# A change to a kernel

A Trainium2 kernel in raw Bass. Each change is traced through the code before it is run; then its result is given, and at the end why.

## The inputs

From the reference program:

~~~python
D_MODEL = 2048
BATCH = 1
SEQ = 256
DEPTH = 1
CHUNK = 64
Q_BLOCK = 128
ROPE_THETA = 500000.0
ROPE_FRACTION = 4
NORM_EPS = 1e-6
ATTN_HEAD_DIM = 128
ATTN_WIDTH = D_MODEL // 2
ATTN_HEADS = ATTN_WIDTH // ATTN_HEAD_DIM
ATTN_KV_HEADS = max(1, ATTN_HEADS // 4)
KV_WIDTH = ATTN_KV_HEADS * ATTN_HEAD_DIM
IDX_HEADS = 8
IDX_HEAD_DIM = 64
TOPK_MAX = 256
RWKV_HEAD_DIM = 64
RWKV_WIDTH = D_MODEL - ATTN_WIDTH
RWKV_HEADS = RWKV_WIDTH // RWKV_HEAD_DIM
DECAY_LORA = 64
ICLR_LORA = 64
GATE_LORA = 64
GN_EPS = 64e-5
MIX_WIDTH = ATTN_WIDTH + RWKV_WIDTH
D_FF = 5632
PROJ_SPLITS = (ATTN_WIDTH, KV_WIDTH, KV_WIDTH,
               IDX_HEADS * IDX_HEAD_DIM, IDX_HEAD_DIM, IDX_HEADS,
               RWKV_WIDTH, RWKV_WIDTH, RWKV_WIDTH,
               DECAY_LORA, ICLR_LORA, GATE_LORA)
PROJ_WIDTH = sum(PROJ_SPLITS)
kernel_name = 'hymba_dsa_rwkv7_macaron_block'
~~~

The reference program's inputs, by name, type and shape:

~~~text
x: float32 [1, 256, 2048]
ffn1_norm: float32 [1, 2048]
ffn1_w_gate: float32 [1, 2048, 5632]
ffn1_w_up: float32 [1, 2048, 5632]
ffn1_w_down: float32 [1, 5632, 2048]
mix_norm: float32 [1, 2048]
w_in: float32 [1, 2048, 5384]
w_out: float32 [1, 2048, 2048]
rwkv_mu_r: float32 [1, 1024]
rwkv_mu_k: float32 [1, 1024]
rwkv_mu_v: float32 [1, 1024]
rwkv_mu_w: float32 [1, 64]
rwkv_mu_a: float32 [1, 64]
rwkv_mu_g: float32 [1, 64]
rwkv_w0: float32 [1, 1024]
rwkv_w2: float32 [1, 64, 1024]
rwkv_a0: float32 [1, 1024]
rwkv_a2: float32 [1, 64, 1024]
rwkv_g2: float32 [1, 64, 1024]
rwkv_k_k: float32 [1, 1024]
rwkv_k_a: float32 [1, 1024]
rwkv_r_k: float32 [1, 16, 64]
rwkv_gn_gain: float32 [1, 1024]
rwkv_gn_bias: float32 [1, 1024]
ffn2_norm: float32 [1, 2048]
ffn2_w_gate: float32 [1, 2048, 5632]
ffn2_w_up: float32 [1, 2048, 5632]
ffn2_w_down: float32 [1, 5632, 2048]
final_norm: float32 [2048]
~~~

## The kernel

This version passes the check below. Parts that the changes do not touch are left out, as marked.

~~~python
from contextlib import ExitStack
import numpy as np
import concourse.bass as bass
from concourse import mybir
F32 = mybir.dt.float32
F32R = mybir.dt.float32r
ALU = mybir.AluOpType
ACT = mybir.ActivationFunctionType
AX = mybir.AxisListType
P = 128
D = 2048
S = 256
TB = S // P
F = 5632
COLS = 512
KD = D // P
# ... lines 17 to 19 left out
RW = 1024
NT = RW // P
SLOTS = 4
KT = 2
GD = KD // KT
GF = KF // KT
FC = F // COLS
DC = D // COLS
# ... lines 28 to 56 left out
        half = rot // 2
# ... lines 58 to 72 left out
def build(nc, a, out):
    with ExitStack() as ctx:
# ... lines 75 to 84 left out
        arena = sb("arena", [P, 11 * UNIT // 4])
        xh = sb("xh", [P, KD, S], F32R)
        xl = sb("xl", [P, KD, S], F32R)
# ... lines 88 to 92 left out
        ident = consts[:, 0:128]
# ... lines 94 to 106 left out
        rstd = ss[:, :, 2:4]
        stage = sb("stage", [P, 2, TB, COLS])
        silu, act = stage[:, 0], stage[:, 1]
# ... lines 110 to 113 left out
        def at(name, shape, where, unit=0, plus=0, dt=F32):
            return nc.alloc_sbuf_tensor_at(name, shape, dt, offset=address[where.name] + unit * UNIT + plus)
        KB = 1024
        fgain = consts[:, 768:768 + D]
        hh = at("hh", [P, KF, S], arena, dt=F32R)
        hl = at("hl", [P, KF, S], arena, plus=KF * S * 4, dt=F32R)
# ... lines 120 to 136 left out
        rows_of = at("rows_of", [P, TB, P], arena, 5, 4 * KB)
# ... lines 138 to 140 left out
        akv = at("akv", [P, TB, RW], arena, 5)
# ... lines 142 to 147 left out
        states = (at("state0", [P, NT, C], arena, 7), at("state1", [P, NT, C], arena, 7, 2 * KB))
        sa = at("sa", [P, RW], arena, 7, 4 * KB)
        hstat = at("hstat", [P, 3, S], arena, 8)
        b_tok = at("b_tok", [P, TB, RW], arena, 8)
        lora_g = at("lora_g", [P, RW], arena, 8, 4 * KB)
        nsys = at("nsys", [P, 1024], arena, 9)
        tinv = at("tinv", [P, 1024], arena, 9, 4 * KB)
        t_plain = at("t_plain", [P, 2 * RH, 32], arena, 9)
        xm = at("xm", [P, 2 * RH, 32], arena, 9, 4 * KB)
# ... lines 157 to 159 left out
        top8 = at("top8", [P, 8], arena, 10, 2 * KB)
        top = [at(f"top{i}", [P, 3 * AH], arena, 10, 2 * KB + 64 + 96 * i) for i in range(TB)]
        packed = at("packed", [P, 2, S], arena, 10, 3 * KB)
        rk = (at("rk0", [P, 4, S], arena, 10), at("rk1", [P, 4, S], stage))
        rk_hi = at("rk_hi", [P, NT, S], arena, 9, dt=F32R)
        rk_lo = (at("rk_lo0", [P, 4, S], arena, 10, dt=F32R), at("rk_lo1", [P, 4, S], stage, dt=F32R))
        lora_gs = at("lora_gs", [P, 1, S], arena, 10, 5 * KB)
        lora_wa = at("lora_wa", [P, 1, S], arena, 10, 6 * KB)
        kr = at("kr", [P, 2, S], arena, 10, 6 * KB)
# ... lines 169 to 174 stand in the diff
        att = ((at("att00", [P, 4, P], arena, 0), at("att01", [P, 4, S], arena, 0, 2 * KB)),
               (at("att10", [P, 4, P], xh), at("att11", [P, 4, S], xh, plus=2 * KB)))
        prob_t = ((at("prob_t00", [P, 1, 4, P], arena, 2), at("prob_t01", [P, 2, 4, P], arena, 2, 2 * KB)),
                  (at("prob_t10", [P, 1, 4, P], xl), at("prob_t11", [P, 2, 4, P], xl, plus=2 * KB)))
        mix_hi_at = (at("mix_hi0", [P, NT, S], arena, 5, dt=F32R), at("mix_hi1", [P, NT, S], arena, 6, dt=F32R))
        mix_lo_at = (at("mix_lo0", [P, NT, S], arena, 7, dt=F32R), at("mix_lo1", [P, NT, S], arena, 8, dt=F32R))
        xq = [(at(f"xq{c}", [P, TB, COLS], arena, (1, 3, 4)[c]), at(f"xr{c}", [P, 1024], arena, (1, 3, 4)[c], 4 * KB))
# ... lines 182 to 195 left out
        psA = pb("psA", [P, TB, COLS])
        psB = pb("psB", [P, TB, COLS])
        psT = pb("psT", [P, 2 * COLS])
        psM = pb("psM", [P, 2 * COLS])
        pA, pB = (ps[:, :, :].rearrange("p b c -> p (b c)") for ps in (psA, psB))
        pT, pM = psT[:, :], psM[:, :]
        PER = 2 * GD
        m0 = FC * PER + DC * GF
# ... lines 204 to 206 left out
        group_used = sem("group_used")
# ... lines 208 to 240 left out
        in_read = sem("in_read")
# ... lines 242 to 255 left out
        def load_group(sp, src, base, n, per, j, ncol=COLS):
# ... lines 257 to 262 left out
        def split_hi(base, n, per, j, ncol=COLS):
# ... lines 264 to 267 left out
            if not (isinstance(n, int) and g + n * per < SLOTS):
                nc.scalar.wait_ge(group_used, n * per + g - SLOTS + 1)
            nc.scalar.copy(whi[:, slot, :, 0:ncol], raw[:, slot, :, 0:ncol]).then_inc(hi_ready, 1)
        def split_lo(base, n, per, j, ncol=COLS):
# ... lines 272 to 274 left out
            if not (isinstance(n, int) and g + n * per < SLOTS):
                nc.vector.wait_ge(group_used, n * per + g - SLOTS + 1)
            nc.vector.tensor_tensor(wlo[:, slot, :, 0:ncol], raw[:, slot, :, 0:ncol],
                                    whi[:, slot, :, 0:ncol].bitcast(F32), ALU.subtract).then_inc(lo_ready, 1)
        def wait_group(base, n, per, j):
            nc.tensor.wait_ge(lo_ready, n * per + base + j + 1)
        def project_tokens(ps, h, l, base, n, per, j, k0, first, last, ncol=COLS, between=None):
            wait_group(base, n, per, j)
            slot = (base + j) % SLOTS
            for t in range(KT):
                if t and between:
                    between()
                for tb in range(TB):
                    tok = slice(tb * P, tb * P + P)
                    for p, (lhs, rhs) in enumerate(((h, whi), (h, wlo), (l, whi))):
                        mm = nc.tensor.matmul(ps[:, tb, 0:ncol], lhs[:, k0 + t, tok], rhs[:, slot, t, 0:ncol],
                                              start=(first and t == 0 and p == 0),
                                              stop=(last and t == KT - 1 and p == 2))
            mm.then_inc(group_used, 1)
# ... lines 294 to 319 left out
        def inverse_dve(f):
            nc.vector.wait_ge(root_ready, f + 1)
            nc.vector.reciprocal(rstd[:, f, :], ss[:, f, 0:2]).then_inc(norm_step, 1)
# ... lines 323 to 331 left out
        def turn_x_quads(f, c):
# ... lines 333 to 336 left out
            into = xq_tiles(f, c)[0].rearrange("p b c -> p (b c)").rearrange("p (q h m j) -> p h m q j", q=4, m=4, h=TB)
# ... lines 338 to 475 left out
        def ffn_act(f, base, first_act):
            def silu_gate(n):
                nc.scalar.wait_ge(group_used, n * PER + (base + GD))
# ... lines 479 to 517 left out
        def ffn_dve(f, base, first_dve):
            def gate_up(n):
                nc.vector.wait_ge(silu_ready, n + (f * FC + 1))
                nc.vector.wait_ge(group_used, n * PER + (base + PER))
                if not (isinstance(n, int) and n == 0 and f == 0):
                    nc.vector.wait_ge(hl_ready, n + f * FC)
                for tb in range(TB):
                    last = nc.vector.scalar_tensor_tensor(act[:, tb, :], psB[:, tb, :], rstd[:, 2 * f, tb:tb + 1],
# ... lines 526 to 532 left out
            def turned_lo(n):
                nc.vector.wait_ge(hh_ready, n + (f * FC + 1))
                for tb in range(TB):
                    last = nc.vector.tensor_tensor(turned_tokens(hl, n, tb), landed[:, tb],
# ... lines 537 to 572 left out
        def add_down(f, down, c):
            nc.vector.wait_ge(group_used, down + (c + 1) * GF)
# ... lines 575 to 585 left out
        def turn_params():
            nc.tensor.wait_ge(const_landed, 16 * (6 + len(_CHANNELS)))
            nc.tensor.transpose(psM[:, 0:P], prow[:, :], ident)
            nc.tensor.transpose(psM[:, P:P + 2], prow2[:, :], ident[0:2, 0:2]).then_inc(params_turned, 1)
# ... lines 590 to 593 left out
        def ffn_pe(f, base):
            def chunk(n, first):
                if not first:
                    nc.tensor.wait_ge(silu_ready, n + f * FC)
                for j in range(GD):
                    if first and j % 2 == 0:
# ... lines 600 to 603 left out
                        elif j == 2:
# ... lines 605 to 610 left out
                    project_tokens(psA, xh, xl, base, n, PER, j, j * KT, j == 0, j == GD - 1,
# ... lines 612 to 614 left out
                elif f == 0:
                    turn_params()
                for j in range(GD):
                    project_tokens(psB, xh, xl, base, n, PER, GD + j, j * KT, j == 0, j == GD - 1)
# ... lines 619 to 622 left out
            down = base + FC * PER
            nc.tensor.wait_ge(silu_ready, (f + 1) * FC)
            nc.tensor.wait_ge(hl_ready, (f + 1) * FC - 1)
            for c in range(DC):
# ... lines 627 to 630 left out
                for j in range(GF):
                    if c == 0 and j == (KF - 4) // KT:
                        nc.tensor.wait_ge(hl_ready, (f + 1) * FC)
                    project_tokens((psA, psB)[c % 2], hh, hl, down, 0, 0, c * GF + j, j * KT,
# ... lines 635 to 638 left out
        KI, WI, LORA = 0, 64, 72
        SMALL = LORA + 192
        NCH = 11
        in_col = [None] + [rkv_col + i * COLS for i in (2, 3, 4, 5, 0, 1)] + [AW + 2 * KVW, AW, 0, COLS]
# ... lines 643 to 648 stand in the diff
                     + [(2, 1, j) for j in (2, 3)] + [(2, 0, j) for j in range(4)]
                     + [(3, part, j) for part in (1, 0) for j in range(4)])
        out_psum = (psA, psB, psM[:, :].rearrange("p (b c) -> p b c", b=TB), psB)
        def in_rows(k0, lo, hi):
            return rows(a["w_in"], k0)[:, :, lo:hi]
        def load_small(sp):
            sp.dma_start(consts[:, P:], a["consts"][:, P:]).then_inc(tables_landed, 16)
            for j in range(GD):
                g = m0 + j
# ... lines 658 to 660 left out
                for at, lo, hi in ((KI, ki_col, rkv_col), (LORA, lora_col, lora_col + 192)):
                    sp.dma_start(raw[:, slot, :, at:at + hi - lo], in_rows(j * KT, lo, hi))\
# ... lines 663 to 666 left out
        def load_in(sp, g0, g1):
            for g in range(g0, g1):
                c, j = g // GD, g % GD
                load_group(sp, in_rows(j * KT, in_col[c], in_col[c] + COLS), m0 + c * GD, 0, 0, j)
        def load_out(sp, g0, g1):
            for g in range(g0, g1):
                if g in (24, 26):
                    xq_store(sp, 2, (24, 26).index(g))
                if g in (27, 29):
                    xq_load(sp, 2, (27, 29).index(g))
                c, part, j = out_order[g]
                load_group(sp, rows(a["w_out"], (4 * part + j) * KT)[:, :, c * COLS:(c + 1) * COLS], w0_out, 0, 0, g)
# ... lines 679 to 681 left out
        def reload_x(sp):
            sp.wait_ge(x_stored, 16 * DC)
            full(sp, "ys", NCHUNK - 1)
            for c in range(DC):
                sp.dma_start(x[:, :, c * COLS:(c + 1) * COLS], x_dram[c]).then_inc(x_back, 16)
        def load_gate(queue):
            full(queue, "st", 2)
# ... lines 689 to 698 left out
        def mix_pool(pool):
            full(pool, "kn", 0)
            stored(pool, "kn", 0)
# ... lines 702 to 705 left out
        def project_channels(ps, cts, base, n, per, j, k0, first, last):
            slot = (base + j) % SLOTS
            for i, ct in enumerate(cts):
                for t in range(KT):
                    for p, (w, h) in enumerate(((whi, xh), (wlo, xh), (whi, xl))):
                        mm = nc.tensor.matmul(ps[:, i * S:(i + 1) * S], w[:, slot, t, ct * P:(ct + 1) * P],
                                              h[:, k0 + t, :], start=(first and t == 0 and p == 0 and i % 2 == 0),
                                              stop=(last and t == KT - 1 and p == 2), skip_group_check=True)
            return mm
        def project_small_tokens(ps, at, step, col, width, base, j, k0, first, last):
            slot = (base + j) % SLOTS
            for t in range(KT):
                for tb in range(TB):
                    tok = slice(tb * P, tb * P + P)
                    for p, (h, w) in enumerate(((xh, whi), (xh, wlo), (xl, whi))):
                        mm = nc.tensor.matmul(ps[:, at + tb * step:at + tb * step + width], h[:, k0 + t, tok],
                                              w[:, slot, t, col:col + width],
                                              start=(first and t == 0 and p == 0 and tb == 0),
                                              stop=(last and t == KT - 1 and p == 2), skip_group_check=True)
            return mm
        def win_small():
            for j in range(GD):
# ... lines 728 to 731 left out
                project_tokens(psA, xh, xl, m0, 0, 0, j, j * KT, j == 0, j == GD - 1, SMALL)
        def spread_scale():
            T.wait_ge(rows_ready, 3)
            ps = fill("scale", 0)
            for tb in range(TB):
                mm = T.matmul(ps[:, tb * P:(tb + 1) * P], rows_of[:, tb, :], ident, start=True, stop=True)
            filled(mm)
        def turn_small():
            T.wait_ge(in_read, 1)
            ps = fill("small", 0)
            for i, (lo, n) in enumerate(((0, P), (P, P), (2 * P, 64))):
                for tb in range(TB):
                    mm = T.transpose(ps[0:n, i * S + tb * P:i * S + tb * P + P], small_tok[:, tb, lo:lo + n], ident)
            filled(mm)
        def small_act():
            ps = full(A, "small", 0)
            A.copy(lora_wa[:, 0, :], ps[:, S:2 * S])
            A.copy(lora_gs[0:64, 0, :], ps[0:64, 2 * S:3 * S])
            aread(A.copy(qi[:, 4, :], ps[:, 0:S]), "small", 0)
        def win_groups(g0, g1):
            for g in range(g0, g1):
                c, j = g // GD, g % GD
                base = m0 + c * GD
                if c >= 2 and j == 0:
                    nc.tensor.wait_ge(in_read, c - 1)
                wait_group(base, 0, 0, j)
# ... lines 758 to 763 stand in the diff
                mm.then_inc(group_used, 1)
        def turned(ps, i):
            return ps[32 * i:32 * i + 32, :].rearrange("p (a j) -> p j a", j=32)
        def tiles(ps):
            return ps[:, :].rearrange("p (t s) -> p t s", s=S)
        def small_out():
            nc.scalar.wait_ge(group_used, m0 + GD)
            rstd_ready(nc.scalar, 1)
            nc.scalar.wait_ge(rows_ready, 1)
            for tb in range(TB):
                row = rstd[:, 1, tb:tb + 1]
                nc.scalar.activation(small_tok[:, tb, 0:64], psA[:, tb, KI:KI + 64], ACT.Copy, scale=row)
                nc.scalar.activation(small_tok[:, tb, 64:128], psA[:, tb, KI:KI + 64], ACT.Copy, scale=row)
                nc.scalar.activation(small_tok[:, tb, 128:320], psA[:, tb, LORA:LORA + 192], ACT.Copy, scale=row)
                last = nc.scalar.activation(widx[:, tb, :], psA[:, tb, WI:WI + IDX_HEADS], ACT.Copy,
                                            scale=widx_scale[:, tb:tb + 1])
            last.then_inc(in_read, 1)
# ... lines 781 to 793 stand in the diff
        def values_out():
            ps = (pA, pB)[KV_COL % 2]
            A.wait_ge(group_used, m0 + (KV_COL + 1) * GD)
            A.wait_ge(in_read, KV_COL)
            for tb in range(TB):
                if tb == TB - 1:
                    need(A, "kr_out")
                last = A.activation(vals[:, tb, :], tiles(ps)[:, 2 + tb, :], ACT.Copy, scale=rstd[:, 1, tb:tb + 1])
            last.then_inc(in_read, 1)
        def index_out():
            A.wait_ge(group_used, m0 + 8 * GD)
            A.wait_ge(in_read, 7)
            full(A, "bonus", 1)
            A.copy(qi[:, 0:4, :], tiles(pB)).then_inc(in_read, 1)
        def q_out(c):
            half = c - KV_COL - 1
            ps = (pA, pB)[c % 2]
            A.wait_ge(group_used, m0 + (c + 1) * GD)
            A.wait_ge(in_read, c)
            if half == 0:
                need(A, "k_roped")
                full(A, "m2", 0)
            for h in range(4):
                last = A.copy(packed[32 * h:32 * h + 32, 0, :], tiles(ps)[0:32, h, :])
            done(last, f"q_packed{half}")
            A.copy(q[:, 4 * half:4 * half + 4, :], tiles(ps)).then_inc(in_read, 1)
        def q_back(half):
            need(A, f"q{half}_roped")
            A.wait_ge(in_read, KV_COL + 2 + half)
            for h in range(4):
                last = A.copy(q[0:32, 4 * half + h, :], packed[32 * h:32 * h + 32, 0, :])
# ... lines 825 to 834 stand in the diff
                  ("ys", 2, T_), ("idx", 0, M_), ("ys", 3, T_), ("idx", 1, T_), ("idx", 2, M_), ("idx", 3, T_), ("mean", 0, M_),
                  ("mean", 1, T_), ("var", 0, M_), ("vb", 0, M_), ("vb", 1, T_), ("g", 0, M_),
                  ("g", 1, M_), ("qk", 0, T_), ("qk", 1, T_), ("pt", 0, M_), ("pt", 1, T_), ("qk", 2, M_), ("pv", 0, T_),
                  ("qk", 3, M_), ("pt", 2, T_), ("pt", 3, M_), ("pv", 1, T_)]
        pair = {(name, i): ps for name, i, ps in rounds}
        number = {(name, i): n for n, (name, i, ps) in enumerate(rounds)}
        before = {name: sum(pair[other] == pair[name] and number[other] < number[name] for other in number)
                  for name in number}
        def fill(name, i):
            if before[name, i]:
                nc.tensor.wait_ge(round_read[pair[name, i]], before[name, i])
            return PAIRS[pair[name, i]]
        def filled(mm):
            mm.then_inc(round_full, 1)
        def full(eng, name, i):
            eng.wait_ge(round_full, number[name, i] + 1)
            return PAIRS[pair[name, i]]
        def read(ins, name, i):
            ins.then_inc(round_read[pair[name, i]], 1)
        def stored(eng, name, i):
            eng.wait_ge(round_read[pair[name, i]], before[name, i] + 1)
        steps = {name: sem("done_" + name) for name in (
            "temp_zero", "shift1", "shift2", "shift3", "shift4", "shift5", "shift6", "k0", "k1", "v0", "v1", "r0", "r1",
# ... lines 858 to 874 left out
        def need(eng, name):
            eng.wait_ge(steps[name], 1)
# ... lines 877 to 881 left out
        V, A, T = nc.vector, nc.scalar, nc.tensor
# ... lines 883 to 887 left out
        def vread(ins, name, i):
            read(ins, name, i)
            stored(nc.vector, name, i)
# ... lines 891 to 893 left out
        def aread(ins, name, i):
            read(ins, name, i)
            stored(nc.scalar, name, i)
# ... lines 897 to 976 left out
        def shares_act(gr, tb):
            n = 2 * gr + tb
            need(A, f"recip{n}")
            for h in range(4):
                g = 2 * AH + 4 * gr + h
                last = A.activation(att[gr][tb][:, h, :], att[gr][tb][:, h, :], ACT.Copy, scale=top[tb][:, g:g + 1])
            done(last, f"shares{n}")
        def turned_probabilities_act(gr, tb):
            n = 2 * gr + tb
            ps = full(A, "pt", n)
# ... lines 987 to 992 left out
        def attended_hi(gr):
            full(A, "pv", gr)
            adone(A.copy(by_block(mix_hi_at[0][:, 4 * gr:4 * gr + 4, :]), attended(gr)), f"att_hi{gr}")
        def attended_lo(gr):
# ... lines 997 to 999 left out
            vread(step, "pv", gr)
        def logits_pe(gr, tb):
            nk = (tb + 1) * P
            ps = fill("qk", 2 * gr + tb)
# ... lines 1004 to 1006 left out
            filled(mm)
        def turn_probabilities_pe(gr, tb):
            n = 2 * gr + tb
            need(T, f"shares{n}")
            ps = fill("pt", n)
            for i in range(1 + tb):
                for h in range(4):
                    at = (4 * i + h) * P
                    mm = T.transpose(ps[:, at:at + P], att[gr][tb][:, h, i * P:(i + 1) * P], ident)
            filled(mm)
        def attend_pe(gr):
            ps = fill("pv", gr)
            for tb in range(TB):
                stored(T, "pt", 2 * gr + tb)
# ... lines 1021 to 1024 left out
            filled(mm)
        def col(name, t):
            c = 3 * KD + NT * _CHANNELS.index("rwkv_" + name) + t
            return pcol[:, c:c + 1]
        def cols(name):
            c = 3 * KD + NT * _CHANNELS.index("rwkv_" + name)
# ... lines 1031 to 1033 left out
        def lerp(arr, t0, n, tag, mus, rows_=P):
# ... lines 1035 to 1038 left out
            for t in range(n):
                last = V.scalar_tensor_tensor(part[:, t, :], diff[:, t, :], mus(t0 + t), part[:, t, :],
                                              ALU.mult, ALU.add)
            vdone(last, tag)
        def shifted(c):
            arr, name = ((k, "k"), (v, "v"), (r, "r"))[(c - 1) // 2]
            return arr, name, 4 * ((c - 1) % 2)
# ... lines 1046 to 1052 stand in the diff
        def lerp_dve(c):
            arr, name, t0 = shifted(c)
            need(V, f"shift{c}")
            m = NT * ("r", "k", "v").index(name) + t0
            for t in range(4):
                last = V.scalar_tensor_tensor(arr[:, t0 + t, :], arr[:, t0 + t, :], mu1[:, m + t:m + t + 1],
                                              temp[:, t, :], ALU.mult, ALU.add)
            vdone(last, f"{name}{(c - 1) % 2}")
        def mask_dve(name, i, dst, m):
            ps = full(V, name, i)
            vread(tt(dst[:, RH * i:RH * i + RH, :], ps[:, :].rearrange("p (j a) -> p j a", a=C),
                     mask2[:, m * C:(m + 1) * C].unsqueeze(1).to_broadcast([P, RH, C]), ALU.mult), name, i)
        def turn_system():
            for i in range(2):
                stored(V, "b0", i)
# ... lines 1068 to 1099 left out
        def scan_sa(c):
            half, blk = c % 2, c // 2
            hp = slice(64 * half, 64 * half + 64)
            ps = full(V, "sa", c)
            vread(tt(sa[hp, :], sa0[hp, blk, :], ps[hp, :], ALU.add), "sa", c)
        def scan_state(c):
            ps = full(V, "st", c)
# ... lines 1107 to 1109 left out
            if c == 0:
                vread(tt(new[:, :, :], s3, ends, ALU.mult), "st", 0)
            else:
                vread(tt(new[:, :, :], old[:, :, :], s3, ALU.add), "st", c)
                vdone(tt(new[:, :, :], new[:, :, :], ends, ALU.mult), f"state{c}")
        def scan_y(c):
# ... lines 1116 to 1118 left out
            vread(tt(yc, yc, ps[:, 0:COLS].rearrange("p (t s) -> p t s", s=C), ALU.add), "ys", c)
        def win_dve():
            def splits(g0, g1):
                for g in range(g0, g1):
                    split_lo(m0, 0, 0, g, SMALL if g < GD else COLS)
            splits(GD + 1, 14)
            stored(V, "small", 0)
            lerp(lora_wa, 0, 1, "lora_wa", lambda t: pcol2[:, 0:1])
            lerp(lora_gs, 0, 1, "lora_g", lambda t: pcol2[0:64, 1:2], 64)
            vdone(V.memset(temp[:, 0:4, 0:1], 0.0), "temp_zero")
            vdone(V.tensor_scalar(mu1[:, :], pcol[:, 3 * KD:3 * KD + 3 * NT], -1.0, 1.0, ALU.mult, ALU.add), "mu1")
# ... lines 1130 to 1138 stand in the diff
                    last = V.tensor_tensor_scan(lsum[:, t, :], keep, sw[:, t, :], 0.0, ALU.mult, ALU.add)
# ... lines 1140 to 1145 stand in the diff
            for t in range(NT):
                last = V.tensor_scalar(kmul[:, t, :], iclr[:, t, :], col("k_a", t), ka1[:, t:t + 1],
                                       ALU.mult, ALU.add)
            vdone(last, "kmul")
            splits(24, 27)
            in_out(2)
# ... lines 1152 to 1154 left out
            lerp_dve(2)
# ... lines 1156 to 1160 left out
            ps = full(V, "kn", 0)
            vread(V.tensor_scalar(hstat[:, 0, :], ps[:, 0:S], 1e-24, None, ALU.max), "kn", 0)
# ... lines 1163 to 1168 left out
            for i in range(2):
                ps = full(V, "kb", i)
                vread(V.scalar_tensor_tensor(kk[:, 4 * i:4 * i + 4, :], kk[:, 4 * i:4 * i + 4, :], -1.0, tiles(ps),
                                             ALU.mult, ALU.mult), "kb", i)
# ... lines 1173 to 1177 left out
            in_out(3)
            splits(38, 40)
            lerp_dve(3)
            splits(40, 42)
            turn_system()
            splits(42, 43)
# ... lines 1184 to 1192 stand in the diff
            splits(46, 47)
            substitute(3, 5)
            splits(47, 48)
            substitute(5, 7)
            splits(48, 49)
            substitute(7, 9)
            splits(49, 50)
            substitute(9, 11)
# ... lines 1201 to 1213 stand in the diff
            splits(56, 57)
            substitute(23, 26)
            splits(57, 58)
            substitute(26, 31)
            turn_plain()
            splits(58, 59)
            turn_diagonal()
            in_out(6)
            splits(59, 60)
            lerp_dve(5)
            splits(60, 61)
            lerp_dve(6)
# ... lines 1226 to 1228 left out
            for t in range(NT):
                last = V.scalar_tensor_tensor(rk[t // 4][:, t % 4, :], r[:, t, :], col("r_k", t), k[:, t, :],
# ... lines 1231 to 1253 left out
            V.wait_ge(in_read, 8)
# ... lines 1255 to 1263 left out
            vdone(V.scalar_tensor_tensor(center[:, :], same_head, -1.0 / C, ident, ALU.mult, ALU.add), "center")
# ... lines 1265 to 1326 left out
        def win_act():
            def splits(g0, g1):
                for g in range(g0, g1):
                    split_hi(m0, 0, 0, g, SMALL if g < GD else COLS)
            def A_scale():
                ps = full(A, "scale", 0)
                aread(A.copy(token_scale[:, :], ps[:, 0:S]), "scale", 0)
            def sigmoids(name, dst, bias, i):
                ps = full(A, name, i)
                for t in range(4):
                    last = A.activation(dst[:, 4 * i + t, :], tiles(ps)[:, t, :], ACT.Sigmoid,
                                        bias=col(bias, 4 * i + t))
                aread(last, name, i)
            def kk_scaled(out, t0, t1, func):
                for t in range(t0, t1):
                    last = A.activation(out[:, t, :], k[:, t, :], func, scale=col("k_k", t))
# ... lines 1343 to 1350 left out
            adone(A.activation(lora_wa[0:64, 0, :], lora_wa[0:64, 0, :], ACT.Tanh), "tanh")
            need(A, "lora_g")
            A.activation(lora_gs[64:P, 0, :], lora_gs[0:64, 0, :], ACT.Sigmoid)
            adone(A.activation(lora_gs[0:64, 0, :], lora_gs[0:64, 0, :], ACT.Sigmoid), "gsig")
# ... lines 1355 to 1366 stand in the diff
            splits(24, 25)
            need(A, "k0")
            kk_scaled(ksq, 0, 4, ACT.Square)
            splits(25, 28)
            shift_act(2)
            kk_scaled(kk, 0, 4, ACT.Copy)
            splits(28, 29)
            need(A, "k1")
            adone(kk_scaled(ksq, 4, 8, ACT.Square), "kk_sq")
            adone(kk_scaled(kk, 4, 8, ACT.Copy), "kk_raw")
# ... lines 1377 to 1405 stand in the diff
                rows_ = slice(64 * i + 32, 64 * i + 64)
                last = A.copy(xm[rows_, :, :], ps[rows_, :].rearrange("p (j s) -> p j s", s=32))
            aread(last, "m1", 0)
            splits(60, 61)
            need(A, "r0")
            shift_act(6)
            copy_tokens("kt", k_tok, 0)
            splits(61, 63)
            ps = full(A, "m2", 0)
# ... lines 1415 to 1417 left out
            aread(last, "m2", 0)
            copy_tokens("kt", k_tok, 1)
# ... lines 1420 to 1424 left out
            for i in range(2):
                copy_tokens("sa0", sa0, i)
            splits(66, 67)
            for i in range(2):
                copy_tokens("gt", gt, i)
# ... lines 1430 to 1432 left out
            for i in range(2):
                stored(A, "bonus", i)
# ... lines 1435 to 1454 left out
            for i in range(2):
                ps = full(A, "mean", i)
                last = A.activation(ysq[:, 4 * i:4 * i + 4, :], tiles(ps), ACT.Square)
            done(last, "y_sq")
            for i in range(2):
                ps = full(A, "mean", i)
                for t in range(4):
                    last = A.activation(y[:, 4 * i + t, :], tiles(ps)[:, t, :], ACT.Copy, scale=col("gn_gain", 4 * i + t))
                aread(last, "mean", i)
            splits(81, 83)
            stored(A, "var", 0)
# ... lines 1466 to 1501 left out
        def copy_tokens(name, dst, i):
            ps = full(A, name, i)
            aread(A.copy(dst[:, i, :], ps[:, :]), name, i)
        def turned_in_place(name, dst):
            full(A, name, 1)
            for i in range(2):
                copy_tokens(name, dst, i)
# ... lines 1509 to 1664 left out
        def scan_sa_pe(c):
# ... lines 1666 to 1668 left out
            if c == 1:
                stored(T, "st", 0)
            else:
                need(T, f"state{c - 1}")
            ps = fill("sa", c)
# ... lines 1674 to 1677 left out
            filled(mm)
        def scan_state_pe(c):
            half, blk = c % 2, c // 2
            hs = slice(64 * half, 64 * half + 64)
            if c:
                stored(T, "sa", c)
            ps = fill("st", c)
            for t in range(NT):
                for par in range(2):
                    jj = par * NT + t
                    T.matmul(ps[64 * par:64 * par + 64, t * C:(t + 1) * C], b_tok[hs, blk, hcol(jj)],
# ... lines 1689 to 1693 left out
            filled(mm)
        def scan_y_pe(c):
            half, blk = c % 2, c // 2
            hs = slice(64 * half, 64 * half + 64)
            if c:
                stored(T, "sa", c)
            ps = fill("ys", c)
# ... lines 1701 to 1714 left out
            filled(mm)
        def win_pe():
            win_small()
            win_groups(GD, GD + 2)
            spread_scale()
            win_groups(GD + 2, 12)
            turn_small()
            win_groups(12, 15)
            T.wait_ge(lora_landed, 32)
            need(T, "tanh")
# ... lines 1725 to 1747 stand in the diff
            for i in range(2):
                stored(T, "vt", i)
# ... lines 1750 to 1757 stand in the diff
            win_groups(58, 59)
            combine_second()
            win_groups(59, 60)
            turn_tokens("kt", lambda t, i: k[:, t, i * P:(i + 1) * P], (1,))
            win_groups(60, 62)
            stored(T, "m2", 0)
            for i in range(2):
                stored(T, "akv", i)
                stored(T, "at", i)
            by_chunk("sa0", lambda hs, b, jj: tt_all[hs, b * RH + jj, :], lambda hs, b, jj: akv[hs, b, jj * C:(jj + 1) * C])
            win_groups(62, 63)
            state_maps()
            win_groups(63, 64)
            for i in range(2):
                stored(T, "bt", i)
                stored(T, "kt", i)
                stored(T, "sa0", i)
            scan_state_pe(0)
            bonus_pe(0)
            win_groups(64, 65)
            for i in range(2):
                stored(T, "gt", i)
            scan_sa_pe(1)
            bonus_pe(1)
            win_groups(65, 66)
            need(T, "r_dec")
            systems("b1", iclr, r, (0,))
            win_groups(66, 67)
            scan_state_pe(1)
            systems("b1", iclr, r, (1,))
            win_groups(67, 68)
            scan_sa_pe(2)
            systems("k1", k, r, (0,))
            win_groups(68, 69)
            systems("k1", k, r, (1,))
            win_groups(69, 70)
            for i in range(2):
                stored(T, "b1", i)
                stored(T, "k1", i)
            scan_y_pe(0)
            win_groups(70, 71)
            scan_y_pe(1)
            scan_state_pe(2)
            win_groups(71, 72)
            scan_sa_pe(3)
            win_groups(72, 73)
            scan_y_pe(2)
            win_groups(73, 74)
# ... lines 1806 to 1808 left out
            win_groups(74, 75)
            index_pe(1)
            index_pe(2)
            win_groups(75, 76)
            index_pe(3)
            win_groups(76, 77)
            for c in range(NCHUNK):
                stored(T, "ys", c)
# ... lines 1817 to 1819 left out
            win_groups(77, 79)
# ... lines 1821 to 1840 left out
        def out_pe():
            for g in range(DC * GD):
                if g == 0:
                    need(T, "mix_lo0")
                    T.wait_ge(in_read, NCH - 1)
# ... lines 1846 to 1849 left out
                if g == 4:
                    T.wait_ge(in_read, NCH)
# ... lines 1852 to 1881 left out
        def out_dve():
            def add(c):
                V.wait_ge(group_used, w0_out + (16, 18, 24, 32)[c])
# ... lines 1885 to 1914 left out
        def mix_dve():
# ... lines 1916 to 1929 left out
            V.tensor_scalar(att_scale[:, :], rstd[:, 1, :], ATT_SCALE, None, ALU.mult).then_inc(rows_ready, 1)
            V.tensor_copy(rows_of[:, :, :], rstd[:, 1, :].unsqueeze(2).to_broadcast([P, TB, P])).then_inc(rows_ready, 1)
# ... lines 1932 to 1941 left out
        def _(sp):
# ... lines 1943 to 1951 left out
            for n, (scaled, c) in enumerate(((scaled_dve, 0), (scaled_act, 1), (scaled_dve, 3), (scaled_act, 2))):
                for tb in range(TB):
                    sp.wait_ge(scaled, TB * (n // 2) + tb + 1)
# ... lines 1955 to 1971 left out
        def _(act):
# ... lines 1973 to 2007 left out
            for c in (1, 2):
                act.wait_ge(gained, c + 1)
                for tb in range(TB):
                    xc = x[:, tb, c * COLS:(c + 1) * COLS]
                    nc.scalar.activation(xc, xc, ACT.Copy, scale=rstd[:, 3, tb:tb + 1]).then_inc(scaled_act, 1)
        @block.vector
        def _(dve):
# ... lines 2015 to 2043 left out
            nc.vector.wait_ge(group_used, base2 + FC * PER + DC * GF)
            for tb in range(TB):
                xc = x[:, tb, (DC - 1) * COLS:DC * COLS]
                nc.vector.scalar_tensor_tensor(xc, psB[:, tb, :], 0.5, xc, ALU.mult, ALU.add).then_inc(half_added, 1)
# ... lines 2048 to 2061 left out
        def _(pe):
            pe.wait_ge(first_landed, 32)
            turn_x(0, 0)
            nc.tensor.transpose(psM[:, 0:KD], prow[0:KD, :], ident[0:KD, 0:KD]).then_inc(params_turned, 1)
# ... lines 2066 to 2094 left out
~~~

## The check

Each version is built for the chip and then run in the instruction-level simulator with its race detector on. The run must end, and the outputs must be finite and agree with the reference within bounds. A version can fail by a data race, a semaphore race, a deadlock, NaN or inf, wrong values, a read of memory that it has not written, or a refusal by the build. The simulator fills memory that was never written with NaN and refuses most reads of bytes that still belong to an earlier tile.

## Change 1, to the kernel above

~~~diff
--- before.py
+++ after.py
@@ -169,6 +169,7 @@
         subst = at("subst", [P, 1024], stage)
         vals = at("vals", [P, TB, S], stage)
         qi = at("qi", [P, 5, S], stage, plus=2 * KB)
+        tokens = at("tokens", [P, TB, COLS], arena, 8, 4 * KB)
         center = at("center", [P, P], stage, plus=7 * KB)
         bx0 = at("bx0", [P, 2 * RH, C], x)
         relu = at("relu", [P, 2, 4, S], arena, 2)
@@ -643,6 +644,7 @@
         m0 = FFN_GROUPS
         w0_out = m0 + NCH * GD
         KV_COL = 8
+        BY_TOKENS = (1, 3, 4, 5)
         out_order = ([(1, 1, j) for j in range(4)] + [(0, 1, j) for j in range(4)]
                      + [(c, 0, j) for c in (0, 1) for j in (0, 1)] + [(2, 1, j) for j in (0, 1)]
                      + [(c, 0, j) for c in (0, 1) for j in (2, 3)]
@@ -758,6 +760,9 @@
                 if c == KV_COL:
                     project_small_tokens(pA, 2 * S, S, 2 * P, 2 * P, base, j, j * KT, j == 0, j == GD - 1)
                     mm = project_channels(pA, (0, 1), base, 0, 0, j, j * KT, j == 0, j == GD - 1)
+                elif c in BY_TOKENS:
+                    project_tokens((psA, psB)[c % 2], xh, xl, base, 0, 0, j, j * KT, j == 0, j == GD - 1)
+                    continue
                 else:
                     mm = project_channels((pA, pB)[c % 2], range(4), base, 0, 0, j, j * KT,
                                           j == 0, j == GD - 1)
@@ -781,13 +786,31 @@
         def scaled(out, tiles_):
             n = out.shape[1]
             return tt(out, tiles_, token_scale[:, :].unsqueeze(1).to_broadcast([P, n, S]), ALU.mult)
+        def tokens_out(c):
+            A.wait_ge(group_used, m0 + (c + 1) * GD)
+            A.wait_ge(in_read, c)
+            if c != BY_TOKENS[0]:
+                full(A, "in", BY_TOKENS[BY_TOKENS.index(c) - 1])
+            for tb in range(TB):
+                last = A.activation(tokens[:, tb, :], (psA, psB)[c % 2][:, tb, :], ACT.Copy, scale=rstd[:, 1, tb:tb + 1])
+            last.then_inc(in_read, 1)
+        def turn_in(c):
+            T.wait_ge(in_read, c + 1)
+            ps = fill("in", c)
+            for i in range(4):
+                for tb in range(TB):
+                    mm = T.transpose(ps[:, i * S + tb * P:i * S + tb * P + P], tokens[:, tb, i * P:(i + 1) * P], ident)
+            filled(mm)
         def in_out(c):
+            half = 4 * ((c - 1) % 2)
+            into = (k, v, r)[(c - 1) // 2][:, half:half + 4, :]
+            if c in BY_TOKENS:
+                vread(V.tensor_copy(into, tiles(full(V, "in", c))), "in", c)
+                return
             ps = (pA, pB)[c % 2]
             nc.vector.wait_ge(group_used, m0 + (c + 1) * GD)
-            if c == 1:
-                stored(nc.vector, "scale", 0)
-            half = 4 * ((c - 1) % 2)
-            scaled((k, v, r)[(c - 1) // 2][:, half:half + 4, :], tiles(ps)).then_inc(in_read, 1)
+            stored(nc.vector, "scale", 0)
+            scaled(into, tiles(ps)).then_inc(in_read, 1)
         def keys_out():
             nc.vector.wait_ge(group_used, m0 + (KV_COL + 1) * GD)
             vdone(scaled(kr[:, :, :], tiles((pA, pB)[KV_COL % 2])[:, 0:2, :]), "kr_out")
@@ -825,10 +848,10 @@
             adone(last, f"q_back{half}")
         PAIRS = (pA, pB, pT, pM)
         T_, M_ = 2, 3
-        rounds = [("scale", 0, T_), ("small", 0, M_), ("z", 0, T_), ("za", 0, M_), ("z", 1, T_), ("za", 1, M_),
-                  ("kn", 0, T_), ("kb", 0, M_), ("kb", 1, T_), ("b0", 0, M_), ("b0", 1, T_), ("k0", 0, T_),
-                  ("k0", 1, M_), ("at", 0, T_), ("at", 1, M_), ("vt", 0, T_), ("vt", 1, M_), ("akv", 0, T_), ("akv", 1, M_),
-                  ("bt", 0, T_), ("bt", 1, M_), ("m1", 0, T_), ("kt", 0, M_), ("m2", 0, T_),
+        rounds = [("scale", 0, T_), ("small", 0, M_), ("z", 0, T_), ("za", 0, M_), ("z", 1, T_), ("za", 1, M_), ("in", 1, T_),
+                  ("kn", 0, T_), ("kb", 0, M_), ("kb", 1, T_), ("in", 3, T_), ("b0", 0, M_), ("b0", 1, T_), ("k0", 0, T_),
+                  ("k0", 1, M_), ("in", 4, M_), ("at", 0, T_), ("at", 1, M_), ("vt", 0, T_), ("vt", 1, M_), ("akv", 0, T_), ("akv", 1, M_),
+                  ("in", 5, T_), ("bt", 0, T_), ("bt", 1, M_), ("m1", 0, T_), ("kt", 0, M_), ("m2", 0, T_),
                   ("kt", 1, M_), ("sa0", 0, T_), ("sa0", 1, M_), ("gt", 0, T_), ("gt", 1, M_), ("st", 0, T_),
                   ("bonus", 0, M_), ("sa", 1, T_), ("bonus", 1, M_), ("b1", 0, M_), ("st", 1, T_), ("b1", 1, M_),
                   ("sa", 2, T_), ("k1", 0, M_), ("k1", 1, M_), ("ys", 0, T_), ("ys", 1, M_), ("st", 2, T_), ("sa", 3, T_),
@@ -1046,7 +1069,10 @@
         def shift_act(c):
             arr, name, t0 = shifted(c)
             need(A, ("temp_zero", "k0", "k1", "v0", "v1", "r0")[c - 1])
-            A.wait_ge(in_read, c + 1)
+            if c in BY_TOKENS:
+                stored(A, "in", c)
+            else:
+                A.wait_ge(in_read, c + 1)
             for t in range(4):
                 last = A.activation(temp[:, t, 1:S], arr[:, t0 + t, 0:S - 1], ACT.Copy, scale=col("mu_" + name, t0 + t))
             done(last, f"shift{c}")
@@ -1130,9 +1156,8 @@
             vdone(V.tensor_scalar(ka1[:, :], cols("k_a"), -1.0, 1.0, ALU.mult, ALU.add), "ka1")
             splits(14, 19)
             V.wait_ge(tables_landed, 16)
+            splits(19, 21)
             in_out(1)
-            splits(19, 21)
-            lerp_dve(1)
             for i in range(2):
                 stored(V, "z", i)
                 for t in range(4 * i, 4 * i + 4):
@@ -1140,6 +1165,7 @@
                 if i:
                     vdone(last, "lsum")
                 splits(21 + i, 22 + i)
+            lerp_dve(1)
             splits(23, 24)
             for i in range(2):
                 stored(V, "za", i)
@@ -1184,9 +1210,9 @@
             mask_dve("k0", 0, kx0, 0)
             mask_dve("k0", 1, kx0, 0)
             splits(43, 44)
-            in_out(4)
             substitute(0, 1)
             splits(44, 45)
+            in_out(4)
             substitute(1, 3)
             splits(45, 46)
             lerp_dve(4)
@@ -1201,13 +1227,13 @@
             splits(50, 51)
             substitute(11, 13)
             splits(51, 52)
-            in_out(5)
             substitute(13, 14)
             splits(52, 53)
             substitute(14, 16)
             splits(53, 54)
             substitute(16, 18)
             splits(54, 55)
+            in_out(5)
             substitute(18, 20)
             splits(55, 56)
             substitute(20, 23)
@@ -1355,12 +1381,14 @@
             splits(16, 18)
             sigmoids("z", sw, "w0", 0)
             sigmoids("za", iclr, "a0", 0)
-            splits(18, 20)
+            splits(18, 19)
+            tokens_out(1)
+            splits(19, 20)
             sigmoids("z", sw, "w0", 1)
             sigmoids("za", iclr, "a0", 1)
-            splits(20, 21)
+            splits(20, 22)
             shift_act(1)
-            splits(21, 24)
+            splits(22, 24)
             need(A, "lsum")
             adone(A.activation(pdec[:, :, :], lsum[:, :, :], ACT.Exp, scale=-DECAY), "p")
             adone(A.activation(pinv[:, :, :], lsum[:, :, :], ACT.Exp, scale=DECAY), "pinv")
@@ -1377,29 +1405,34 @@
             splits(29, 33)
             stored(A, "kn", 0)
             adone(A.activation(hstat[:, 1, :], hstat[:, 0, :], ACT.Sqrt), "kk_root")
-            splits(33, 39)
+            splits(33, 35)
+            tokens_out(3)
+            splits(35, 39)
             shift_act(3)
             splits(39, 40)
             A.wait_ge(x_stored, 16 * DC)
             for i in range(2):
                 ps = full(A, "b0", i)
                 aread(A.copy(bx0[:, RH * i:RH * i + RH, :], ps[:, :].rearrange("p (j a) -> p j a", a=C)), "b0", i)
-            splits(40, 45)
+            splits(40, 43)
+            tokens_out(4)
+            splits(43, 45)
             shift_act(4)
             splits(45, 46)
             turned_in_place("at", a_tok)
             splits(46, 51)
             for i in range(2):
                 copy_tokens("vt", v_tok, i)
-            splits(51, 53)
+            tokens_out(5)
+            splits(51, 54)
+            turned_in_place("akv", akv)
+            splits(54, 57)
+            for i in range(2):
+                copy_tokens("bt", b_tok, i)
+            splits(57, 58)
             need(A, "v1")
             shift_act(5)
-            splits(53, 54)
-            turned_in_place("akv", akv)
-            splits(54, 56)
-            for i in range(2):
-                copy_tokens("bt", b_tok, i)
-            splits(56, 60)
+            splits(58, 60)
             need(A, "tt_diag")
             ps = full(A, "m1", 0)
             for i in range(2):
@@ -1725,23 +1758,29 @@
             decay_and_rate(0)
             win_groups(15, 17)
             decay_and_rate(1)
-            win_groups(17, 28)
+            win_groups(17, 18)
+            turn_in(1)
+            win_groups(18, 28)
             T.wait_ge(tables_landed, 16)
             need(T, "kk_sq")
             head_sums("kn", ksq)
             win_groups(28, 32)
             need(T, "kk_inv")
             spread("kb", hstat)
-            win_groups(32, 36)
+            win_groups(32, 34)
+            turn_in(3)
+            win_groups(34, 36)
             need(T, "b_dec")
             need(T, "a_dec")
             systems("b0", iclr, kk)
             win_groups(36, 39)
             need(T, "k_dec")
             systems("k0", k, kk)
-            win_groups(39, 42)
+            win_groups(39, 41)
+            turn_in(4)
+            win_groups(41, 43)
             turn_tokens("at", lambda t, i: kk[:, t, i * P:(i + 1) * P])
-            win_groups(42, 47)
+            win_groups(43, 47)
             need(T, "v1")
             turn_tokens("vt", lambda t, i: v[:, t, i * P:(i + 1) * P])
             win_groups(47, 50)
@@ -1750,8 +1789,10 @@
                 stored(T, "k0", i)
             by_chunk("akv", lambda hs, b, jj: kx0[hs, b * RH + jj, :], lambda hs, b, jj: v_tok[hs, b, hcol(jj)])
             win_groups(50, 52)
+            turn_in(5)
+            win_groups(52, 54)
             turn_tokens("bt", lambda t, i: iclr[:, t, i * P:(i + 1) * P])
-            win_groups(52, 57)
+            win_groups(54, 57)
             combine_first()
             win_groups(57, 58)
             turn_tokens("kt", lambda t, i: k[:, t, i * P:(i + 1) * P], (0,))
~~~

### Trace

1. The hunks, in order.
 - `tokens` [P,2,512] fp32, 4 KiB, is placed at arena unit 8 + 4 KiB.
 - `BY_TOKENS = (1,3,4,5)`.
 - `win_groups` uses `project_tokens` into psB, psB, psA, psB for those columns.
 - New `tokens_out` (ScalarE; `group_used`, `in_read`) and `turn_in` (TensorE; rounds "in"); `in_out` now copies from psT/psM.
 - `rounds` gains in1 (T), in3 (T), in4 (M), in5 (T).
 - `shift_act` waits on `stored(A,"in",c)`.
 - The `win_dve`, `win_act` and `win_pe` schedules move.

2. Whose bytes does `tokens` take? hh+hl is 2·44·256·4 = 90112 = 11·8192 bytes, so UNIT is 8 KiB. `tokens` covers 4–8 KiB of unit 8, which is the second half of `b_tok` and all of `lora_g`. `hstat` ends at 3 KiB. The first write waits `A.wait_ge(group_used, m0 + (c + 1) * GD)`, so every FFN matmul that read hl has finished. `b_tok` is written by `copy_tokens("bt", b_tok, i)`, after `full(A,"bt",i)`. That count includes in5, so the transposes reading `tokens` are done. `load_gate` first waits `full(queue,"st",2)`, much later; its DMA lines are left out. No printed use collides.

3. Reuse of `tokens` between columns: `full(A, "in", previous)` holds column 3 until in1 is transposed, 4 until in3, and 5 until in4. `turn_in(c)` waits `in_read >= c+1`, attached to the second activation. The Trainium skill states that ScalarE's queue is strict FIFO, and the increment rides on an engine instruction, so both halves are written.

4. Projection and layout. `project_tokens` puts tb 0 and tb 1 in separate banks (512 fp32 each), with start on t=0, p=0 of each. It increments `group_used` itself, and `continue` skips the outer increment: one per group. The second `wait_group` repeats a satisfied wait. Output [token, column] is scaled by `rstd[:,1,tb]`. Transposing block i yields channel i·128+p at column i·256+tb·128+token, the layout of `tiles(ps)[:, i, :]`. The scaling replaces `token_scale` once, not twice. ScalarE already passed `rstd_ready(nc.scalar, 1)` in `small_out`. All transposes are fp32 from SBUF to PSUM, as in `turn_small`.

5. Can `in_read` be met by the wrong increment? small gives 1, and column 1 (ScalarE) gives 2. `in_out(2)` gives 3 on VectorE, after `in_out(1)`, which needed `full in1`, which followed `in_read >= 2`. Column 3 waits for 3 and gives 4; column 4 waits for 4 and gives 5; column 5 gives 6. `in_out(6)` gives 7, behind `full in5`. The increments form one chain, and `win_groups` waits c−1: group 24 needs 2, group 32 needs 3, group 40 needs 4, group 48 needs 5, group 56 needs 6. Each accumulator is read before it is overwritten.

6. Round order against TensorE order: decay 1 after group 16, in1 after 17, kn after 27, kb after 31, in3 after 33, b0 after 35, k0 after 38, in4 after 40, at after 42, vt after 46, akv after 49, in5 after 51, bt after 53, m1 after 56. That is the list's order. Each `fill` waits for all earlier reads of its pair, so mixed ScalarE and VectorE increments of `round_read` stay ordered. A bank is never filled while being read.

7. First-trip deadlock check. A split of group g needs groups up to g−4 used. ScalarE does hi 18 (group 14), `tokens_out(1)` (group 15), hi 19 (15), then z1 and za1. TensorE passes group 17; in1's fill needs scale, z0 and z1 read, which follows. VectorE does lo 19 and lo 20 (group 16), then `in_out(1)`. ScalarE does hi 20, hi 21 (group 17), then `shift_act(1)`. VectorE then runs lo 21; lo 22 needs hi 22, after `shift_act(1)`; then `lerp_dve(1)`. `need(A,"lsum")` does not depend on anything behind it on ScalarE. There is no cycle.

8. Column 3: ScalarE does hi 34 (group 30), then `tokens_out(3)` (group 31). TensorE runs 32 and 33, then in3, whose pair waits for kb1's read. Could VectorE stall before `in_out(3)`? Some split lines are left out, but the next printed ones are `splits(38, 40)`. Lo 37 needs group 33, used before `turn_in(3)`, and hi 37 follows `tokens_out(3)`. `shift_act(3)` comes after hi 38 (group 34), which TensorE reaches after in3. Progress holds.

9. Column 4: hi 42 needs group 38, and `tokens_out(4)` needs group 39. VectorE's lo 43 needs hi 43, after `tokens_out(4)`. in4's fill on M needs k0's second mask, before `splits(43, 44)`. Lo 44 needs group 40, which precedes `turn_in(4)`. `in_out(4)` then frees M for "at", and `shift_act(4)` proceeds.

10. Column 5 is tightest, since in5 on T waits for akv0's read. ScalarE does `tokens_out(5)` (group 47), hi 51 to 53 (group 49, used before akv), then the akv copies. That releases in5 after groups 50 and 51. VectorE does lo 54, needing hi 54 (after akv) and group 50, then `in_out(5)`. ScalarE's hi 56 needs group 52, whose lo was done before `in_out(5)`; bt needs T free, freed by `in_out(5)`. Hi 57 needs group 53. `shift_act(5)` then precedes hi 58, and VectorE's lo 58 comes before `lerp_dve(5)`. The chain drains.

11. Moved and removed waits. `need(A,"v1")` now follows akv and bt; TensorE needed v1 before vt, and `full` of akv comes later still. `temp` keeps its guard in `shift_act`'s own `need`, and `shift_act(6)` already ran after these copies. `stored(nc.vector,"scale",0)` now guards columns 2 and 6, the remaining `token_scale` readers; column 1 reads none. `shift_act` waits for the VectorE copy through `stored(A,"in",c)`, so it never reads `arr` early, and `vread` orders the lerp after it.

12. Weighing: no fault was found. The riskiest new access is `tokens` inside `b_tok`'s upper half with in5 queued behind akv. It is closed by `full(A,"bt",1)`, counting in5, and by the akv copies standing before `splits(54, 57)`. The left-out arena placements and split lines leave some doubt. The forecast is a pass.

Verdict before the run: it passes the check (chance of passing: 86 in 100).

### Result

The version passed the check. It also gave the right result on a Trainium2 chip.

## Why change 1 passed

A near version read memory that it had not written, or went out of bounds:

~~~text
RuntimeError: Attempt to read data for sbuf tensor qi_106 (id: 78) accessed memory that's potentially conflicting with
  - tokens_107 (line 115, 
~~~

From that version to this one:

~~~diff
--- before.py
+++ after.py
@@ -170,5 +170,5 @@
         vals = at("vals", [P, TB, S], stage)
         qi = at("qi", [P, 5, S], stage, plus=2 * KB)
-        tokens = at("tokens", [P, TB, COLS], stage, plus=4 * KB)
+        tokens = at("tokens", [P, TB, COLS], arena, 8, 4 * KB)
         center = at("center", [P, P], stage, plus=7 * KB)
         bx0 = at("bx0", [P, 2 * RH, C], x)
@@ -852,5 +852,5 @@
                   ("kn", 0, T_), ("kb", 0, M_), ("kb", 1, T_), ("in", 3, T_), ("b0", 0, M_), ("b0", 1, T_), ("k0", 0, T_),
                   ("k0", 1, M_), ("in", 4, M_), ("at", 0, T_), ("at", 1, M_), ("vt", 0, T_), ("vt", 1, M_), ("akv", 0, T_), ("akv", 1, M_),
-                  ("bt", 0, T_), ("bt", 1, M_), ("in", 5, M_), ("m1", 0, T_), ("kt", 0, M_), ("m2", 0, T_),
+                  ("in", 5, T_), ("bt", 0, T_), ("bt", 1, M_), ("m1", 0, T_), ("kt", 0, M_), ("m2", 0, T_),
                   ("kt", 1, M_), ("sa0", 0, T_), ("sa0", 1, M_), ("gt", 0, T_), ("gt", 1, M_), ("st", 0, T_),
                   ("bonus", 0, M_), ("sa", 1, T_), ("bonus", 1, M_), ("b1", 0, M_), ("st", 1, T_), ("b1", 1, M_),
@@ -1234,9 +1234,9 @@
             substitute(16, 18)
             splits(54, 55)
+            in_out(5)
             substitute(18, 20)
             splits(55, 56)
             substitute(20, 23)
             splits(56, 57)
-            in_out(5)
             substitute(23, 26)
             splits(57, 58)
@@ -1427,8 +1427,8 @@
             splits(51, 54)
             turned_in_place("akv", akv)
-            splits(54, 56)
+            splits(54, 57)
             for i in range(2):
                 copy_tokens("bt", b_tok, i)
-            splits(56, 58)
+            splits(57, 58)
             need(A, "v1")
             shift_act(5)
@@ -1790,7 +1790,7 @@
             by_chunk("akv", lambda hs, b, jj: kx0[hs, b * RH + jj, :], lambda hs, b, jj: v_tok[hs, b, hcol(jj)])
             win_groups(50, 52)
+            turn_in(5)
+            win_groups(52, 54)
             turn_tokens("bt", lambda t, i: iclr[:, t, i * P:(i + 1) * P])
-            win_groups(52, 54)
-            turn_in(5)
             win_groups(54, 57)
             combine_first()
~~~

`tokens` is held through four columns, so its bytes must stay free from column 1 to in5. At arena unit 8 plus 4 KB it covers the upper half of `b_tok` (2·1024·4 = 8 KiB). The place it could break is the write of `b_tok`: `turn_in(5)` precedes `turn_tokens("bt", ...)` on TensorE. ("in", 5) stands before ("bt", 0) in `rounds`, so the copies' `full(A, name, i)` counts in5's finished transposes.

The near version put `tokens` in `stage` at 4 to 8 KiB. `qi`, 5·256·4 = 5 KiB from 2 KB, covers 2 to 7. Row `qi[:, 4, :]`, at 6 to 7 KiB, is written by `aread(A.copy(qi[:, 4, :], ps[:, 0:S]), "small", 0)` before `tokens_out(1)`: the z sigmoids ahead of it need the lora rows made after `stored(V, "small", 0)`. Each `tokens_out` then overwrote that row, and the simulator refused the read of `qi` that conflicted with `tokens`. The message names that pair; that row 4 was the one read is likely.

The deciding rule, from the check and message, is that the simulator refuses most reads of a later tile's bytes under the earlier name. In unit 8, the near version's in5 after bt would have met `b_tok`; that combination is not run.

The trace in hindsight. The forecast was right. Step 2 decided it, with step 12 naming the same lines: `b_tok` is written only after `full(A,"bt",i)`, which counts in5.

Step 11 is false in "columns 2 and 6, the remaining `token_scale` readers": `keys_out` also calls `scaled`, so column 8 reads it too, later on VectorE behind the same wait, and the conclusion stands.

The group numbers in steps 5 to 10 recount correctly. Step 2 inferred UNIT as 8 KiB from the `hh` and `hl` sizes, since that line is left out; the load of `lora_g` also rested on left-out lines. Step 8 left some VectorE splits unseen. The pass settles these doubts for the simulator, and the stated chip run gave the right result.

To carry over. When a change puts a new buffer over shared bytes, compare its byte range with every tile there, including one row written early and read late, and check that its last reader is counted before the next tile's first write.
